# A change to a kernel

A Trainium2 kernel in raw Bass. Each change is traced through the code before it is run; then its result is given, and at the end why.

## The inputs

From the reference program:

~~~python
D_MODEL = 2048
BATCH = 1
SEQ = 256
DEPTH = 1
CTX_LEN = 256
GRID_W = 64
CHUNK = 128
EPS = 1e-6
ADA_CHUNKS = 6
R_HEADS = 8
R_DK = 64
R_DV = 128
R_QK = R_HEADS * R_DK
R_WIDTH = R_HEADS * R_DV
ROPE_BASE = 10000.0
M_HEADS = 4
M_DK = 128
M_DV = 256
M_QK = M_HEADS * M_DK
M_WIDTH = M_HEADS * M_DV
M_CONV = 3
M_N_GATES = 2 * 2 * M_HEADS
P_HEADS = 8
P_NKEYS = 128
P_EXPERTS = P_NKEYS * P_NKEYS
P_DQ = 256
P_TOPK = 16
P_BLOCK = 128
IN_SPLITS = (R_QK, R_QK, R_WIDTH, R_WIDTH, M_QK, M_QK, M_WIDTH, M_WIDTH, M_N_GATES, D_MODEL, D_MODEL)
IN_COLS = 2 * R_QK + 2 * R_WIDTH + 2 * M_QK + 2 * M_WIDTH + M_N_GATES + 2 * D_MODEL
N_MEM = 256
NEG = -1e30
POOL_WINDOWS = (2, 4, 8, 16)
POOL_GROUPS = 4
POOL_GW = D_MODEL // 8
POOL_W = POOL_GROUPS * POOL_GW
SWA_CONFIGS = ((128, 1), (512, 4), (2048, 16))
SWA_GROUPS = 3
SWA_HPG = 4
SWA_HEADS = SWA_GROUPS * SWA_HPG
HEAD_DIM = 128
SWA_QKV = SWA_HEADS * HEAD_DIM
SWA_OUT = SWA_HPG * HEAD_DIM
BLK = 128
GLA_HEADS = 4
def setup_inputs(seed=0):
    out = dict(first_inputs(seed))
    for name, value in second_inputs(seed + 1).items():
        if name != "x":
            out[name + "_2"] = value
    return out
def setup_inputs(seed=0):
    import zlib
    import numpy as np
    out = dict(_drawn_inputs(seed))
    spreads = {}
    factors = {}
    for name, (base, spread) in spreads.items():
        noise = np.random.default_rng([zlib.crc32(name.encode()), seed]).standard_normal(out[name].shape)
        drawn = base * np.exp(spread * noise) if base else spread * noise
        out[name] = jnp.asarray(drawn.astype(out[name].dtype))
    for name, factor in factors.items():
        out[name] = (out[name] * factor).astype(out[name].dtype)
    return out
~~~

## The kernel

This version passes the check below. Parts that the changes do not touch are left out, as marked.

~~~python
from contextlib import ExitStack
import numpy as np
import concourse.bass as bass
from concourse import mybir
F32 = mybir.dt.float32
F32R = mybir.dt.float32r
U32 = mybir.dt.uint32
ALU = mybir.AluOpType
ACT = mybir.ActivationFunctionType
AX = mybir.AxisListType.X
ds = bass.ds
P = 128
T = 256
TB = T // P
D = 2048
KB = D // P
CG = 512
EPS = 1e-6
SLOTS = 4
TILE_K = 4
R_HEADS, R_DK, R_DV = 8, 64, 128
M_HEADS, M_DK, M_DV = 4, 128, 256
RQ, RK, RV, RG, MQ, MK, MV, MO, MG = 0, 512, 1024, 2048, 3072, 3584, 4096, 5120, 6144
GR, GM = 6160, 8208
# ... lines 25 to 28 left out
PEER_H, PEER_K, PEER_TOP = 8, 128, 16
HP = 2 * PEER_H
# ... lines 31 to 44 left out
        self.eng, self.sem, self.n, self.moved = eng, sem, 0, 0
# ... lines 46 to 50 left out
        self.first, self.per, self.moved = self.n, per, i * per
# ... lines 52 to 54 left out
def phase_semaphores(nc, ctx):
    held = []
    ctx.callback(nc.all_engine_barrier)
    ctx.callback(lambda: nc.clear_and_free_semaphores(held))
    def sem(name):
        held.append(nc.alloc_semaphore(name=name))
        return held[-1]
    return sem
# ... lines 63 to 103 left out
def rows_of(ap):
    return ap.rearrange("(r c) -> r c", c=P)
def tokens_of(ap):
    return ap.rearrange("(b p) d -> p b d", p=P)
def k_tile(w, s, cols):
    return w[s * TILE_K * P:(s + 1) * TILE_K * P, cols].rearrange("(k p) n -> p k n", p=P)
class WeightRing:
    def __init__(self, nc, ctx):
        self.tile = ctx.enter_context(nc.sbuf_tensor("weight_ring", [P, SLOTS, TILE_K, CG], F32))
        self.landed = [ctx.enter_context(nc.semaphore(f"weight_landed{s}")) for s in range(SLOTS)]
        self.used = ctx.enter_context(nc.semaphore("weight_used"))
        self.granted = ctx.enter_context(nc.semaphore("weight_slot_granted"))
        self.turn = 0
    def load(self, sp, s, src, turn):
        if not (isinstance(turn, int) and turn == 0):
            sp.wait_ge(self.used, (turn - 1) * SLOTS + (s + 1))
            sp.sem_inc(self.granted, 1)
        sp.dma_start(self.tile[:, s], src).then_inc(self.landed[s], 16)
    def load_turn(self, sp, sources, turn):
        for s in range(SLOTS):
            self.load(sp, s, sources[s], turn)
    def arrived(self, pe, s, turn):
        pe.wait_ge(self.landed[s], (turn + 1) * 16)
def turn_of(w, cols):
    return [k_tile(w, s, cols) for s in range(SLOTS)]
def gemm_token_major(pe, ring, pieces, lhs, outs, before, tb_done):
    n = len(pieces) * TILE_K
    last_tb = len(outs) - 1
    for tb, out in enumerate(outs):
        before(tb)
        for i, (slot, turn) in enumerate(pieces):
            if tb == 0:
                ring.arrived(pe, slot, turn)
            for kk in range(TILE_K):
                k = i * TILE_K + kk
                mm = pe.matmul(out, lhs(k, tb), ring.tile[:, slot, kk, :], start=(k == 0), stop=(k == n - 1))
            if tb == last_tb:
# ... lines 141 to 281 stand in the diff
        width = [TB if at is None else 2 * TB for _, at in CHUNKS]
        first_out = [sum(width[:c]) for c in range(N)]
        first_quarter = [sum(QUARTERS[:c]) for c in range(N)]
        OUT_BANKS, SUM_BANK = 5, 7
        out_bank = lambda q: ps[:, 2 + q % OUT_BANKS]
        ADA1, ADA2 = 2 * D // CG, 4 * D // CG
        assert sum(QUARTERS) == ADA2 * SLOTS
        COND_SLOTS, PIECES, ACCS = 4, 2, 4
        SUM_GROUPS, SUM_M = 4, 32
        PIECE_K = TILE_K // PIECES
        BY_SCALAR = 2
# ... lines 293 to 302 left out
        cond_bias, cond_rows = e.lat[:, 0, RG:RG + CG], e.lat[:, 1, RG:RG + CG]
        group_rows = lambda j: slice(SUM_M * j, SUM_M * j + ROWS_EACH)
        bias_zero = sem("cond_bias_zero")
        gate_rows, gates_out, gates_turned = e.lat[0:2 * N_GATES, 0, 0:2 * T], sem("gates_out"), sem("gates_turned")
# ... lines 307 to 309 left out
        x_summed, x_ready, ctx_ready = sem("h1_summed"), sem("h1_ready"), sem("ctx_h1_ready")
        pick_ready, pick_zero, gate_hi_ready, gate_lo_ready = sem("pick_ready"), sem("pick_zero"), sem("gate_hi_ready"), sem("gate_lo_ready")
        gates_kept = sem("gates_kept")
        rows_of_group = lambda ap, j: ap.rearrange("(r j n) -> j r n", n=CG, j=SUM_GROUPS)[j]
        blocks = lambda ap: ap.rearrange("p (b t) -> p b t", b=TB)
        x_lo, x_sum = (lambda k: e.hT_lo[:, :, k]), (lambda k: e.x[:, :, k * P:(k + 1) * P])
# ... lines 316 to 321 stand in the diff
                    g, s = divmod(q, SLOTS)
                    rows = k_tile(io["w_ada"][0], s, slice((g + ADA1) * CG, (g + ADA1 + 1) * CG))
                    for piece in range(PIECES * q, PIECES * (q + 1)):
                        at, first = piece % COND_SLOTS, piece % PIECES * PIECE_K
                        if piece >= COND_SLOTS:
                            sp.wait_ge(cond_used, piece - COND_SLOTS + 1)
                        sp.dma_start(cond_tile[:, at], rows[:, first:first + PIECE_K]).then_inc(cond_landed[at], 16)
                if m == BIAS_AT:
                    sp.wait_ge(bias_zero, 1)
                    for j in range(SUM_GROUPS):
                        sp.dma_start(cond_bias[group_rows(j)], rows_of_group(io["b_ada"][0, 2 * D:6 * D], j)).then_inc(cond_bias_in, 16)
                first = CHUNKS[c + 1][0] if c + 1 < N else GR
                ring.load(sp, t, k_tile(w_in, t, slice(first, first + CG)), base + c + 1)
            sp.wait_ge(cond_ready, 1)
            for j in range(SUM_GROUPS):
                sp.dma_start(rows_of_group(e.mod_rows[0], j), cond_rows[group_rows(j)]).then_inc(cond_stored, 16)
# ... lines 338 to 356 stand in the diff
                        half(k + 1)
            def columns(c):
                first, at_context = CHUNKS[c]
                if c == N - 1:
                    act.wait_ge(cond_done, ADA2 // SUM_GROUPS)
# ... lines 362 to 364 left out
                for j in range(width[c]):
                    if j < width[c] - 1:
                        act.wait_ge(tb_done, sum(width[:c]) - c + j + 1)
                    else:
                        act.wait_ge(split.free, split.free_after((c + 1) * SLOTS))
                    cols, at = (e.lat[:, j], first) if j < TB else (e.cxt[:, j - TB], at_context)
                    dst, src = cols[:, at:at + CG], out_bank(first_out[c] + j)
                    if first in (MV, MV + CG):
                        at += (first - MV) // M_DV
# ... lines 374 to 379 stand in the diff
                if m + 1 < SLOTS:
                    modulate((m + 1) * TILE_K)
                if m % SLOTS == 0 and m:
                    columns(m // SLOTS - 1)
                if m == SLOTS:
                    act.wait_ge(gates_in, 16)
                    act.activation(w_gate_hi, w_gate, ACT.Copy).then_inc(gate_hi_ready, 1)
            columns(N - 1)
        @block.gpsimd
        def _(pool):
            for m in range(TILES + 1):
                split.write_lo(pool, ring, (m % SLOTS, base + m // SLOTS), m)
                if m == 0:
                    pool.memset(pick[:], 0.0).then_inc(pick_zero, 1)
                    pool.wait_ge(pick_zero, 1)
                    pool.memset(pick[:, ROWS_EACH:ROWS_EACH + 1], 1.0).then_inc(pick_ready, 1)
                if m == SLOTS:
                    pool.wait_ge(gate_hi_ready, 1)
                    pool.tensor_tensor(w_gate_lo, w_gate, w_gate_hi, ALU.subtract).then_inc(gate_lo_ready, 1)
                if m == BIAS_AT - 1:
                    pool.wait_ge(split.free, split.free_after(CONTEXT * SLOTS))
                    pool.memset(cond_bias, 0.0).then_inc(bias_zero, 1)
        @block.tensor
        def _(pe):
            def lhs(k, j):
                if j < TB:
# ... lines 406 to 435 stand in the diff
                    for k in range(KB):
                        pe.matmul(ps[0:2 * N_GATES, 1, j * T:(j + 1) * T], w_gate_split[:, k].rearrange("p a n -> p (a n)"), hi(k),
                                  start=(k == 0), stop=(k == KB - 1), skip_group_check=True)
                        mm = pe.matmul(ps[0:N_GATES, 1, j * T:(j + 1) * T], w_gate_hi[:, k], lo(k), start=False, stop=(k == KB - 1), skip_group_check=True)
                mm.then_inc(gates_done, 1)
            def turn_gates():
                pe.wait_ge(gates_out, 1)
# ... lines 443 to 450 stand in the diff
                    gate_columns()
                if m == CONTEXT * SLOTS + 2:
                    turn_gates()
                for r in sums_after(m):
# ... lines 455 to 460 left out
        def _(dve):
            step = e.dve_step
            def sum_x(k):
                dve.tensor_scalar(x_sum(k), blocks(e.hT[:, k]), e.scale1[:, k, 0:1], e.ada[:, k, 0:1], ALU.mult, ALU.add).then_inc(x_summed, 1)
            def low_x(k):
                dve.wait_ge(h_out, k + 1)
                dve.tensor_tensor(x_lo(k), x_sum(k), blocks(e.hT_hi[:, k]), ALU.subtract).then_inc(x_ready, 1)
            def low_ctx(k):
                dve.wait_ge(ctx_out, k + 1)
                dve.tensor_tensor(e.chT_lo[k], e.ch_sum[k], e.chT_hi[:, k], ALU.subtract).then_inc(ctx_ready, 1)
            def quarter(q):
                g, s = divmod(q, SLOTS)
                so_far = ps[:, SUM_BANK]
                for piece in range(PIECES * q, PIECES * (q + 1)):
                    at = piece % COND_SLOTS
                    dve.wait_ge(cond_landed[at], (piece // COND_SLOTS + 1) * 16)
                    for kk in range(PIECE_K):
                        k = s * TILE_K + piece % PIECES * PIECE_K + kk
                        if k == KB - 1 and g >= ACCS:
                            dve.wait_ge(cond_done, g // SUM_GROUPS)
                        if k == 0:
                            x = dve.tensor_scalar(so_far, cond_tile[:, at, kk], e.cT[:, k, 0:1], None, ALU.mult)
                        else:
                            x = dve.scalar_tensor_tensor(so_far if k < KB - 1 else cond_acc[g % ACCS], cond_tile[:, at, kk], e.cT[:, k, 0:1], so_far,
                                                         ALU.mult, ALU.add)
                        if kk < PIECE_K - 1:
                            step(x)
                    x.then_inc(cond_used, 1)
# ... lines 489 to 505 stand in the diff
                quarter(q)
            dve.wait_ge(gates_turned, 1)
            dve.wait_ge(e.gate_bias_in, 16)
            both = ps[:, 1, 0:8 * N_GATES].rearrange("p (j a g) -> p j a g", j=4, a=2)
            step(dve.tensor_tensor(e.gates[:], both[:, :, 0], e.gate_bias[:].unsqueeze(1).to_broadcast([P, 4, N_GATES]), ALU.add))
            dve.tensor_tensor(e.gates[:], both[:, :, 1], e.gates[:], ALU.add).then_inc(gates_kept, 1)
# ... lines 512 to 518 stand in the diff
        if n >= skip:
            ring.load(sp, n % SLOTS, src, turn + n // SLOTS)
def pieces_of(first, count, turn):
    return [(n % SLOTS, turn + n // SLOTS) for n in range(first, first + count)]
def used_after(tiles, turn):
    return turn * SLOTS + tiles
class WeightSplit:
    HALF = TILE_K // 2
    def __init__(self, nc, ctx, sem, name):
        self.hi, self.lo = (ctx.enter_context(nc.sbuf_tensor(f"{name}_{part}", [P, 4, self.HALF, CG], F32R)) for part in ("hi", "lo"))
        self.hi_ready, self.first_ready, self.free = sem(f"{name}_hi_ready"), sem(f"{name}_first_ready"), sem(f"{name}_free")
    def place(self, slot, h):
        return (2 * slot + h) % 4
    def free_after(self, tiles):
        return tiles * 2 + 4
    def write_hi(self, act, ring, piece, m):
        slot, turn = piece
        ring.arrived(act, slot, turn)
        for h in range(2):
            act.wait_ge(self.free, m * 2 + (h + 1))
            act.activation(self.hi[:, self.place(slot, h)], ring.tile[:, slot, h * self.HALF:(h + 1) * self.HALF], ACT.Copy).then_inc(self.hi_ready, 1)
    def write_lo(self, pool, ring, piece, m, halves=(0, 1)):
        slot, _ = piece
        for h in halves:
            at = self.place(slot, h)
            pool.wait_ge(self.hi_ready, m * 2 + (h + 1))
            pool.tensor_tensor(self.lo[:, at], ring.tile[:, slot, h * self.HALF:(h + 1) * self.HALF], self.hi[:, at],
                               ALU.subtract).then_inc(ring.used if h else self.first_ready, 1)
def gemm_split(pe, ring, split, pieces, m, lhs, banks, wait_free, tb_done):
    n = len(pieces) * TILE_K
    for t, (slot, turn) in enumerate(pieces):
        for h in range(2):
            at = split.place(slot, h)
            if h == 0:
                pe.wait_ge(split.first_ready, m + (t + 1))
            else:
                pe.wait_ge(ring.used, turn * SLOTS + (slot + 1))
            for tb, out in enumerate(banks):
# ... lines 557 to 564 left out
                if tb == len(banks) - 1:
                    mm.then_inc(split.free, 1)
                elif t == len(pieces) - 1 and h == 1:
                    mm.then_inc(tb_done, 1)
# ... lines 569 to 587 left out
def phase_first_block(nc, e):
    ring, ps, io, lat, cxt = e.ring, e.ps, e.io, e.lat, e.cxt
    with ExitStack() as ctx:
        sem = phase_semaphores(nc, ctx)
        sb = lambda name, shape, dt=F32: ctx.enter_context(nc.sbuf_tensor(name, shape, dt))
# ... lines 593 to 595 left out
        split, M0 = e.split, e.split_tiles
        base, w_in = ring.turn, io["w_in"][0]
# ... lines 598 to 600 left out
        N = N_COLS + 2 * N_OUT
# ... lines 602 to 617 left out
        X, Y, V, U = 4, 5, 6, 7
# ... lines 619 to 621 left out
        turned = mix[:, 0:4096].rearrange("p (f a t) -> p f a t", a=2, t=T)
# ... lines 623 to 635 left out
        J, R, H = 2 * TB, 2 * M_HEADS, M_HEADS
        ew = mix[:, 0:2048].rearrange("p (i j t) -> p i j t", i=2, t=T)
        M = mix[0:R, 2048:2560].rearrange("p (d t) -> p d t", d=2)
# ... lines 639 to 651 left out
        PER_SLOT = 3
# ... lines 653 to 686 left out
        cols_out, out_done = sem("block_cols_out"), sem("block_out_done")
# ... lines 688 to 692 left out
        centred, squared, var_ready, root_ready, normed = sem("hn_centred"), sem("hn_squared"), sem("hn_var"), sem("hn_root"), sem("hn_normed")
# ... lines 694 to 702 left out
        block = ctx.enter_context(nc.Block())
# ... lines 704 to 713 left out
        def _(sp):
# ... lines 715 to 741 left out
        def _(pool):
            for m in range(1, SLOTS_ALL):
                split.write_lo(pool, ring, (m % SLOTS, base + m // SLOTS), M0 + m)
        @block.tensor
        def _(pe):
            def lhs(m, k, tb):
                c = m // SLOTS
                if c < Y0:
                    return e.h_split(k, tb)
                if c < W0:
                    return y_hi[:, k, tb], y_lo[:, k, tb]
                return m_hi(k)[:, tb], m_lo(k)[:, tb]
            def dense(m):
                c, t = divmod(m, SLOTS)
                g, first, count = group_of(m)
# ... lines 757 to 761 left out
                for h, tb in ((0, 0), (1, 0), (0, 1), (1, 1)) if last else ((0, 0), (0, 1), (1, 0), (1, 1)):
# ... lines 763 to 772 left out
                    for kk in range(split.HALF):
                        k = t * TILE_K + h * split.HALF + kk
                        hi, lo = lhs(m, k, tb)
# ... lines 776 to 1299 left out
        act.activation(ps_row, t, ACT.Square, accum_out=ss[:, j:j + 1]).then_inc(squares, 1)
# ... lines 1301 to 1314 left out
    ring, ps, io, TOP = e.ring, e.ps, e.io, PEER_TOP
    with ExitStack() as ctx:
        sem = phase_semaphores(nc, ctx)
        sb = lambda name, shape, dt=F32: ctx.enter_context(nc.sbuf_tensor(name, shape, dt))
        base, N, NB = ring.turn, HP * PEER_K // CG, CG // P
# ... lines 1320 to 1342 left out
        ss, rstd = sb("ss2", [P, TB]), sb("rstd2", [P, TB])
# ... lines 1344 to 1348 left out
        half, half_f = sb("pair_half", [P, 2, R_PICKS], U32), sb("pair_half_f", [P, 2, R_PICKS])
# ... lines 1350 to 1363 left out
        g_pre, xn = mem[0], (h2[:, 0], up[:, 0])
# ... lines 1365 to 1369 left out
        var_ready, root_ready = sem("var2_ready"), sem("root2_ready")
        h2_ready, turned, turned_out = sem("h2_ready"), sem("h2_turned"), sem("h2_turned_out")
# ... lines 1372 to 1379 left out
        rows_spread, rows_out, x2_ready, x2_squared, xf_ready, xf_squared = sem("tail_rows_spread"), sem("tail_rows_out"), sem("x2_ready"), sem("x2_squared"), sem("xf_ready"), sem("xf_squared")
        x2_var, x2_root, bank_summed = sem("x2_var_ready"), sem("x2_root_ready"), sem("bank_summed")
        rows_in, xn_ready, xn_turned, hi_out, lo_out = sem("tail_rows_in"), sem("pre_xn_ready"), sem("pre_xn_turned"), sem("pre_hi_out"), sem("pre_lo_out")
# ... lines 1383 to 1398 left out
        block = ctx.enter_context(nc.Block())
# ... lines 1400 to 1861 left out
def phase_second_projection(nc, e):
    ring, ps, io, p2 = e.ring, e.ps, e.io, e.p2
    with ExitStack() as ctx:
        sem = phase_semaphores(nc, ctx)
        sb = lambda name, shape, dt=F32: ctx.enter_context(nc.sbuf_tensor(name, shape, dt))
        split, base, w_in = e.split2, ring.turn, io["w_in_2"][0]
        CHUNKS = SECOND_CHUNKS
        N, GATE0 = len(CHUNKS), CHUNKS.index(S_GATE)
# ... lines 1870 to 1886 left out
        H, DV, C = 4, 256, 64
# ... lines 1888 to 1915 left out
        cols_out, gate_out = sem("in2_cols_out"), sem("in2_gate_out")
# ... lines 1917 to 1925 left out
        gla_squared, var_ready, root_ready = sem("gla_squared"), sem("gla_var"), sem("gla_root")
        pooled, pooled_out, mix_done, mixed_ready = sem("pooled"), sem("pooled_out"), sem("mix_done"), sem("mixed_ready")
        block = ctx.enter_context(nc.Block())
# ... lines 1929 to 1954 left out
        def _(pool):
            split.write_lo(pool, ring, (0, base), 0, halves=(1,))
            pool.memset(qpad[:], 0.0).then_inc(pad_zero, 1)
            for m in range(1, SLOTS_ALL + 1):
                split.write_lo(pool, ring, (m % SLOTS, base + m // SLOTS), m)
        @block.tensor
        def _(pe):
            X, Y, V, U = 4, 5, 6, 7
# ... lines 1963 to 2118 left out
        def _(act):
            X, Y, U = 4, 5, 7
# ... lines 2121 to 2209 left out
        def _(dve):
            step = e.dve_step
            Y, V, U = 5, 6, 7
# ... lines 2213 to 2371 left out
def phase_second_merge(nc, e):
    ring, ps, io, p2 = e.ring, e.ps, e.io, e.p2
    with ExitStack() as ctx:
        sem = phase_semaphores(nc, ctx)
        sb = lambda name, shape: ctx.enter_context(nc.sbuf_tensor(name, shape, F32))
        split, M0, base, N = e.split2, e.split2_tiles, ring.turn, D // CG
        pad_to_line(nc, ctx, "pad_merge2")
        sig = sb("gate2", [P, 2, TB, CG])
        parts, ss, rstd = sb("ss5_parts", [P, TB, N]), sb("ss5", [P, TB]), sb("rstd5", [P, TB])
        turned, hi_out, lo_out, taken = sem("m2_turned"), sem("m2_hi_out"), sem("m2_lo_out"), sem("m2_banks_taken")
# ... lines 2382 to 2384 left out
        post_in, squares, var_ready, root_ready = sem("g_post_in"), sem("squares5"), sem("var5_ready"), sem("root5_ready")
        x_back, out_ready, stored = sem("x_back"), sem("out_ready"), sem("stored")
        w_in = io["w_in_2"][0]
# ... lines 2388 to 2402 left out
        ALL, PAIRS = len(table), 3
        assert ALL % SLOTS == 0
        ended = {m + 1: g for m, (g, t, count, _) in enumerate(table) if t == count - 1}
        out_bank = lambda g, tb: ps[:, 2 * (g % PAIRS) + tb]
# ... lines 2407 to 2412 left out
        Y_HI, Y_LO = SQ, SQ + YB * P
# ... lines 2414 to 2432 left out
        block = ctx.enter_context(nc.Block())
        @block.sync
        def _(sp):
# ... lines 2436 to 2460 left out
        def _(pool):
            for m in range(1, ALL):
                split.write_lo(pool, ring, (m % SLOTS, base + m // SLOTS), M0 + m)
        @block.tensor
        def _(pe):
            def turn(fill):
# ... lines 2467 to 2472 left out
                for a in range(2):
                    for tb in range(TB):
                        at, k = (a * TB + tb) * P, 2 * fill + a
                        src = p2[:, tb, y_at[k]:y_at[k] + P] if fill < FILLS_Y else merged[:, tb, (k - YB) * P:(k - YB + 1) * P]
                        tr = pe.transpose(ps[:, 6 + fill % 2, at:at + P], src, e.ident[:])
                tr.then_inc(turned, 1)
            def dense(m):
                slot = m % SLOTS
# ... lines 2481 to 2486 left out
                for h, tb in ((0, 0), (1, 0), (0, 1), (1, 1)) if last else ((0, 0), (0, 1), (1, 0), (1, 1)):
# ... lines 2488 to 2496 left out
                    for kk in range(split.HALF):
                        k = k0 + h * split.HALF + kk
                        hi, lo = (block_of(Y_HI, k, tb), block_of(Y_LO, k, tb)) if of_y else e.h_split(k, tb)
                        out, w_hi, w_lo = out_bank(g, tb), split.hi[:, at, kk], split.lo[:, at, kk]
# ... lines 2501 to 2513 left out
        def _(act):
# ... lines 2515 to 2550 left out
        def _(dve):
# ... lines 2552 to 2602 left out
            for tb in range(TB):
# ... lines 2604 to 2611 left out
                for n in range(N):
                    dve.scalar_tensor_tensor(piece(o, tb, n), piece(o, tb, n), rstd[:, one], piece(x_again, tb, n), ALU.mult, ALU.add).then_inc(out_ready, 1)
# ... lines 2614 to 2616 left out
def pad_to_line(nc, ctx, name):
    gap = -next_place(nc) % LINE
    if gap:
        ctx.enter_context(nc.sbuf_tensor(name, [P, gap // 4], F32))
def next_place(nc):
    return -(-nc.sbuf_base // 32) * 32
def build(nc, io, out):
    with ExitStack() as ctx:
        sb = lambda name, shape, dt=F32: ctx.enter_context(nc.sbuf_tensor(name, shape, dt))
        rounded = lambda name, shape, at: nc.alloc_sbuf_tensor_at(name, shape, F32R, offset=at)
        sem = lambda name: ctx.enter_context(nc.semaphore(name))
        e = Shared()
        e.io, e.out = io, out
        e.ps = ctx.enter_context(nc.psum_tensor("banks", [P, 8, CG], F32))
        pad_to_line(nc, ctx, "pad_ring")
        e.ring = WeightRing(nc, ctx)
# ... lines 2633 to 2635 left out
        e.hT = sb("h_T", [P, KB, T])
        e.ident = sb("identity", [P, P])
        e.cols_a, e.cols_b = sb("cols_a", [P, P]), sb("cols_b", [P, 92])
        e.cT, e.ada, e.scale1 = sb("cond_T", [P, KB, 2]), sb("modulation_cols", [P, 2 * KB, 2]), sb("modulation_scale", [P, KB, 2])
# ... lines 2640 to 2642 left out
        e.dve_step = Steps(nc.vector, sem("dve_steps"))
# ... lines 2644 to 2651 left out
        with ExitStack() as block1:
# ... lines 2653 to 2658 left out
            e.split_tiles = 0
            with ExitStack() as proj:
                chT_at = next_place(nc)
                e.chT = proj.enter_context(nc.sbuf_tensor("ctx_h_T", [P, KB, T], F32))
# ... lines 2663 to 2670 stand in the diff
        e.split2 = WeightSplit(nc, ctx, sem, "block2_weights")
        phase_peer(nc, e)
        with ExitStack() as block2:
            sb2 = lambda name, shape: block2.enter_context(nc.sbuf_tensor(name, shape, F32))
            p2_at = next_place(nc)
# ... lines 2676 to 2689 left out
    io = {
        name: nc.dram_tensor(name, a.shape, mybir.dt.from_np(a.dtype), kind="ExternalInput").ap() for name, a in arrays.items()}
# ... lines 2692 to 2695 left out
~~~

## The check

Each version is built for the chip and then run in the instruction-level simulator with its race detector on. The run must end, and the outputs must be finite and agree with the reference within bounds. A version can fail by a data race, a semaphore race, a deadlock, NaN or inf, wrong values, a read of memory that it has not written, or a refusal by the build. The simulator fills memory that was never written with NaN and refuses most reads of bytes that still belong to an earlier tile. The race detector takes semaphore waits and drains, with what follows from them, as order. Queue order serves between TensorE's matmuls and transposes, except in the row-tile case below; on another engine it does not order a compute instruction's write after an earlier compute instruction's read, whatever the distance. It also counts as data races, when nothing orders them, two engines on one PSUM bank and 32-partition quadrant, reads included; two matmuls from different row tiles of one tiling mode into one bank and quadrant; and two Pool instructions in which different Q7 cores both read or both write the same 16 partitions, the cores being counted from each operand's start partition. A wait on an engine's compute instruction covers its earlier compute instructions. Most reads of SBUF or PSUM bytes last written under another tensor's name are refused, padding included.

## Change 1, to the kernel above

~~~diff
--- before.py
+++ after.py
@@ -141,141 +141,52 @@
                 mm.then_inc(ring.used, 1)
         if tb != last_tb:
             mm.then_inc(tb_done, 1)
-def phase_modulation(nc, e):
-    ring, ps = e.ring, e.ps
-    with ExitStack() as ctx:
-        sb = lambda name, shape: ctx.enter_context(nc.sbuf_tensor(name, shape, F32))
-        sem = phase_semaphores(nc, ctx)
-        rows_a = sb("rows_a", [P, P])
-        rows_b = sb("rows_b", [92, P])
-        raw, xn = e.cxt[:, :, 0:D], e.lat[:, 1, 0:TB * D].rearrange("p (b d) -> p b d", b=TB)
-        TILE_M = 32
-        cond_wide = sb("cond_wide", [P, KB, TILE_M])
-        ss = sb("square_sums", [P, 4])
-        rstd = sb("rstd", [P, 4])
-        rows_in, x_in, ctx_in = sem("rows_in"), sem("x_in"), sem("ctx_in")
-        silu_done, rows_turned, cols_ready, wide_zero = sem("silu_done"), sem("rows_turned"), sem("cols_ready"), sem("wide_zero")
-        squares, var_ready, root_ready, xn_ready = sem("squares"), sem("var_ready"), sem("root_ready"), sem("xn_ready")
-        rows_out, cond_turned = sem("cond_rows_out"), sem("cond_turned")
-        x_turned, x_out, ada_ready = sem("x_turned"), sem("x_turned_out"), sem("ada_ready")
-        HALVES, QUARTERS = 2, D // CG
-        ADA1, TILES = HALVES * KB // SLOTS, HALVES * KB
-        cond_rows = e.lat[:, 0, 0:HALVES * CG].rearrange("p (h n) -> p h n", h=HALVES)
-        assert QUARTERS == TILE_K and QUARTERS * TILE_M == P
-        normed = [xn[:, 0], xn[:, 1], raw[:, 0], raw[:, 1]]
-        X_FROM = 10
-        block = ctx.enter_context(nc.Block())
-        @block.sync
-        def _(sp):
-            for i in range(TILES):
-                k, half = divmod(i, HALVES)
-                ring.load(sp, i % SLOTS, e.io["w_ada"][0][k * P:(k + 1) * P, half * D:(half + 1) * D].rearrange("p (j n) -> p j n", n=CG), i // SLOTS)
-            ring.load_turn(sp, turn_of(e.io["w_in"][0], slice(RK, RK + CG)), ADA1)
-        @block.scalar
-        def _(act):
-            io = e.io
-            for dst, vec in ((rows_b[0:16], io["c"][0]), (rows_b[16:32], io["c_ctx"]), (rows_b[56:72], io["g_pre_2"][0]),
-                             (rows_b[72:88], io["g_mem_2"][0]), (rows_b[88:92], io["b_alpha_2"][0]),
-                             (rows_a[0:96], io["b_ada"][0]), (rows_a[96:112], io["norm1_g"][0]),
-                             (rows_a[112:128], io["norm2_g"][0])):
-                act.dma_start(dst, rows_of(vec)).then_inc(rows_in, 16)
-            act.dma_start(rows_b[32:56], io["m_conv"][0].rearrange("j (r c) -> (j r) c", c=P)).then_inc(rows_in, 16)
-            act.dma_start(e.ident[:], io["k_ident"]).then_inc(rows_in, 16)
-            act.dma_start(e.x[:], tokens_of(io["x"][0])).then_inc(x_in, 16)
-            act.dma_start(raw, tokens_of(io["ctx"][0])).then_inc(ctx_in, 16)
-            act.wait_ge(rows_in, 160)
-            act.activation(rows_b[0:32], rows_b[0:32], ACT.Silu).then_inc(silu_done, 1)
-            act.wait_ge(x_in, 16)
-            act.wait_ge(ctx_in, 16)
-            for j, t in enumerate((e.x[:, 0], e.x[:, 1], raw[:, 0], raw[:, 1])):
-                if j:
-                    act.wait_ge(squares, j)
-                act.activation(xn[:, 0], t, ACT.Square, accum_out=ss[:, j:j + 1]).then_inc(squares, 1)
-            act.wait_ge(var_ready, 1)
-            act.activation(rstd[:], rstd[:], ACT.Sqrt).then_inc(root_ready, 1)
-            for k in range(KB):
-                act.wait_ge(x_turned, k + 1)
-                bank = ps[:, 4 + k % 2]
-                act.activation(e.hT[:, k], bank[:, 0:T], ACT.Copy)
-                act.activation(e.chT[:, k], bank[:, T:2 * T], ACT.Copy).then_inc(x_out, 1)
-            e.split.write_hi(act, ring, (0, ADA1), 0)
-        @block.vector
-        def _(dve):
-            step = e.dve_step
-            dve.memset(cond_wide[:], 0.0).then_inc(wide_zero, 1)
-            dve.wait_ge(rows_turned, 1)
-            step(dve.tensor_copy(e.cols_b[:], ps[:, 6, 0:92]))
-            dve.wait_ge(wide_zero, 1)
-            pair = ps[:, 6, 0:32].rearrange("p (v k) -> p k v", v=2)
-            dve.tensor_copy(cond_wide[:, :, 0:2], pair).then_inc(cols_ready, 1)
-            step(dve.tensor_copy(e.cT[:], pair))
-            dve.wait_ge(rows_turned, 2)
-            step(dve.tensor_copy(e.cols_a[:], ps[:, 7, 0:P]))
-            dve.wait_ge(squares, 4)
-            dve.tensor_scalar(rstd[:], ss[:], 1.0 / D, EPS, ALU.mult, ALU.add).then_inc(var_ready, 1)
-            dve.wait_ge(root_ready, 1)
-            step(dve.reciprocal(rstd[:], rstd[:]))
-            for j, t in enumerate((e.x[:, 0], e.x[:, 1], raw[:, 0], raw[:, 1])):
-                dve.tensor_scalar(normed[j], t, rstd[:, j:j + 1], None, ALU.mult).then_inc(xn_ready, 1)
-            for half in range(HALVES):
-                dve.wait_ge(ring.used, TILES - HALVES + half + 1)
-                dve.tensor_copy(cond_rows[:, half], ps[:, half]).then_inc(rows_out, 1)
-            for half in range(HALVES):
-                n = slice(half * KB, (half + 1) * KB)
-                dve.wait_ge(cond_turned, half + 1)
-                step(dve.tensor_tensor(e.ada[:, n].rearrange("p (j i) v -> p j i v", j=QUARTERS),
-                                       ps[:, 6 + half].rearrange("p (i j m) -> p j i m", j=QUARTERS, m=TILE_M)[:, :, :, 0:2],
-                                       e.cols_a[:, n].rearrange("p (j i) -> p j i", j=QUARTERS).unsqueeze(3).to_broadcast([P, QUARTERS, CG // P, 2]), ALU.add))
-            dve.scalar_tensor_tensor(e.scale1[:], e.ada[:, KB:2 * KB], 1.0,
-                                     e.cols_a[:, 96:112].unsqueeze(2).to_broadcast([P, KB, 2]),
-                                     ALU.add, ALU.mult).then_inc(ada_ready, 1)
-            dve.wait_ge(ada_ready, 1)
-        @block.tensor
-        def _(pe):
-            pe.sem_inc(e.split.free, e.split.free_after(0))
-            pe.wait_ge(rows_in, 160)
-            pe.wait_ge(silu_done, 1)
-            pe.transpose(ps[:, 6, 0:92], rows_b[:], e.ident[0:92, 0:92]).then_inc(rows_turned, 1)
-            pe.transpose(ps[:, 7, 0:P], rows_a[:], e.ident[:]).then_inc(rows_turned, 1)
-            pe.wait_ge(cols_ready, 1)
-            for i in range(TILES):
-                k, half = divmod(i, HALVES)
-                ring.arrived(pe, i % SLOTS, i // SLOTS)
-                for j in range(QUARTERS):
-                    at = slice(j * TILE_M, (j + 1) * TILE_M)
-                    mm = pe.matmul(ps[at, half], cond_wide[:, k], ring.tile[:, i % SLOTS, j], start=(k == 0), stop=(k == KB - 1),
-                                   tile_position=(0, j * TILE_M))
-                mm.then_inc(ring.used, 1)
-                f = i - X_FROM
-                if 0 <= f < KB:
-                    if f == 0:
-                        pe.wait_ge(xn_ready, 4)
-                    if f >= 2:
-                        pe.wait_ge(x_out, f - 1)
-                    for j in range(4):
-                        tr = pe.transpose(ps[:, 4 + f % 2, j * P:(j + 1) * P], normed[j][:, f * P:(f + 1) * P], e.ident[:])
-                    tr.then_inc(x_turned, 1)
-            for half in range(HALVES):
-                pe.wait_ge(rows_out, half + 1)
-                for i in range(CG // P):
-                    tr = pe.transpose(ps[:, 6 + half, i * P:(i + 1) * P], cond_rows[:, half, i * P:(i + 1) * P], e.ident[:])
-                tr.then_inc(cond_turned, 1)
-    ring.turn += ADA1
-def phase_projection(nc, e):
+def phase_opening(nc, e):
     ring, ps, io = e.ring, e.ps, e.io
     with ExitStack() as ctx:
         sem = phase_semaphores(nc, ctx)
         sb = lambda name, shape, dt=F32: ctx.enter_context(nc.sbuf_tensor(name, shape, dt))
         tb_done, cols_out, gates_in, gates_done = sem("tb_done"), sem("cols_out"), sem("gates_in"), sem("gates_done")
         split = e.split
-        cond_tile = sb("cond_ring", [P, 4, TILE_K // 2, CG])
         w_gate = e.lat[:, 0, 0:KB * N_GATES].rearrange("p (k n) -> p k n", n=N_GATES)
         w_gate_split = sb("w_gate_split", [P, KB, 2, N_GATES], F32R)
         w_gate_hi, w_gate_lo = w_gate_split[:, :, 0], w_gate_split[:, :, 1]
-        w_in, base = io["w_in"][0], ring.turn
+        w_in = io["w_in"][0]
+        cond_at = next_place(nc)
+        cond_tile = sb("cond_ring", [P, 4, TILE_K // 2, CG])
+        early = lambda name, shape, at: nc.alloc_sbuf_tensor_at(name, shape, F32, offset=cond_at + at)
+        raw, xn = e.cxt[:, :, 0:D], e.lat[:, 1, 0:TB * D].rearrange("p (b d) -> p b d", b=TB)
+        TILE_M = 32
+        rows_a, rows_b = early("rows_a", [P, P], 0), early("rows_b", [92, P], 512)
+        cond_wide = early("cond_wide", [P, KB, TILE_M], 1024)
+        ss, rstd = early("square_sums", [P, 4], 3072), early("rstd", [P, 4], 3104)
+        rows_in, x_in, ctx_in = sem("rows_in"), sem("x_in"), sem("ctx_in")
+        silu_done, rows_turned, cols_ready, wide_zero = sem("silu_done"), sem("rows_turned"), sem("cols_ready"), sem("wide_zero")
+        squares, var_ready, root_ready, xn_ready = sem("squares"), sem("var_ready"), sem("root_ready"), sem("xn_ready")
+        stage_out, stage_turned, stage_ready = sem("stage_rows_out"), sem("stage_turned"), sem("stage_ready")
+        x_turned, x_out, ctx_turned_out, ada_used = sem("x_turned"), sem("x_turned_out"), sem("ctx_turned_out"), sem("ada_used")
+        stage_rows = e.lat[:, 0, 2 * CG:4 * CG].rearrange("p (h n) -> p h n", h=2)
+        normed = [xn[:, 0], xn[:, 1], raw[:, 0], raw[:, 1]]
+        STAGES = KB // TILE_K
+        PAIRS = KB // 2
+        ADA_TILES = STAGES * PAIRS
+        OPENING = STAGES * (PAIRS + 1)
+        X_FROM, X_PER = 4, 4
+        PIECES_FROM = 3
+        assert OPENING % SLOTS == 0 and 4 * TILE_M == P
+        ada_before = lambda i: i - i // (PAIRS + 1)
+        is_weight = lambda i: i % (PAIRS + 1) == PAIRS
+        base = ring.turn + OPENING // SLOTS - 1
+        ada_landed = [sem(f"ada_landed{s}") for s in range(SLOTS)]
+        ada_turn = lambda i: sum(1 for n in range(i % SLOTS, i + 1, SLOTS) if not is_weight(n))
+        assert ring.turn == 0 and all((s * (PAIRS + 1) + PAIRS) % SLOTS == s for s in range(STAGES))
+        bank_of = lambda s: ps[:, s % 2]
+        turned_of = lambda s: ps[:, 6 + s % 2].rearrange("p (i k a m) -> p k a i m", k=2, a=2, m=TILE_M)
+        ada_of = lambda s: e.ada[:].rearrange("p (a b i) v -> p b a i v", a=2, b=STAGES)[:, s]
+        bias_of = lambda s: e.cols_a[:, 0:2 * KB].rearrange("p (a b i) -> p b a i", a=2, b=STAGES)[:, s].unsqueeze(3).to_broadcast([P, 2, TILE_K, 2])
         CHUNKS = ((RK, 0), (RV, 512), (RV + CG, 1024), (MK, 1536), (MV, 2048), (MV + CG, 2560), (MQ, None), (RQ, None))
         CONTEXT, GATES_AT = 6, 3
-        QUARTERS = (8, 10, 10, 10, 10, 10, 6, 0)
+        QUARTERS = (2, 12, 12, 12, 11, 11, 4, 0)
         N = len(CHUNKS)
         BIAS_AT = CONTEXT * SLOTS + 4
         TILES = N * SLOTS
@@ -316,6 +227,24 @@
         block = ctx.enter_context(nc.Block())
         @block.sync
         def _(sp):
+            sp.dma_start(e.x[:], tokens_of(io["x"][0])).then_inc(x_in, 16)
+            sp.dma_start(raw, tokens_of(io["ctx"][0])).then_inc(ctx_in, 16)
+            for i in range(OPENING):
+                s, k = divmod(i, PAIRS + 1)
+                before, slot = i - SLOTS, i % SLOTS
+                if before >= 0 and is_weight(before):
+                    sp.wait_ge(ring.used, base * SLOTS + before // (PAIRS + 1) + 1)
+                elif before >= 0:
+                    sp.wait_ge(ada_used, ada_before(before) + 1)
+                if before >= 0:
+                    sp.sem_inc(ring.granted, 1)
+                if is_weight(i):
+                    sp.dma_start(ring.tile[:, slot], k_tile(w_in, s, slice(RK, RK + CG))).then_inc(ring.landed[slot], 16)
+                else:
+                    for kk in range(2):
+                        rows = io["w_ada"][0][(2 * k + kk) * P:(2 * k + kk + 1) * P, 0:2 * D]
+                        sp.dma_start(ring.tile[:, slot, 2 * kk:2 * kk + 2], rows.rearrange("p (a n) -> p a n", a=2)[:, :, s * CG:(s + 1) * CG]).then_inc(ada_landed[slot], 16)
+            sp.wait_ge(ada_used, ADA_TILES)
             for m in range(TILES):
                 c, t = divmod(m, SLOTS)
                 for q in quarters_of(m):
@@ -338,19 +267,42 @@
             sp.wait_ge(cond_stored, 16 * SUM_GROUPS)
         @block.scalar
         def _(act):
+            for dst, vec in ((rows_b[0:16], io["c"][0]), (rows_b[16:32], io["c_ctx"]), (rows_b[56:72], io["g_pre_2"][0]),
+                             (rows_b[72:88], io["g_mem_2"][0]), (rows_b[88:92], io["b_alpha_2"][0]),
+                             (rows_a[0:96], io["b_ada"][0]), (rows_a[96:112], io["norm1_g"][0]),
+                             (rows_a[112:128], io["norm2_g"][0])):
+                act.dma_start(dst, rows_of(vec)).then_inc(rows_in, 16)
+            act.dma_start(rows_b[32:56], io["m_conv"][0].rearrange("j (r c) -> (j r) c", c=P)).then_inc(rows_in, 16)
+            act.dma_start(e.ident[:], io["k_ident"]).then_inc(rows_in, 16)
+            act.wait_ge(rows_in, 160)
+            act.activation(rows_b[0:32], rows_b[0:32], ACT.Silu).then_inc(silu_done, 1)
+            act.wait_ge(x_in, 16)
+            act.wait_ge(ctx_in, 16)
+            for j, t in enumerate((e.x[:, 0], e.x[:, 1], raw[:, 0], raw[:, 1])):
+                if j:
+                    act.wait_ge(squares, j)
+                act.activation(xn[:, 0], t, ACT.Square, accum_out=ss[:, j:j + 1]).then_inc(squares, 1)
+            act.wait_ge(var_ready, 1)
+            act.activation(rstd[:], rstd[:], ACT.Sqrt).then_inc(root_ready, 1)
+            for k in range(KB):
+                act.wait_ge(x_turned, k + 1)
+                act.activation(e.hT[:, k], ps[:, 4 + k % 2, 0:T], ACT.Copy).then_inc(x_out, 1)
             act.dma_start(e.gate_bias[:], io["m_gate_bias"][0].rearrange("a b c -> (a b c)").partition_broadcast(P)).then_inc(e.gate_bias_in, 16)
             act.dma_start(w_gate, w_in[:, MG:MG + N_GATES].rearrange("(k p) n -> p k n", p=P)).then_inc(gates_in, 16)
+            act.wait_ge(ctx_turned_out, KB)
             def modulate_x(k):
-                if k < BY_SCALAR:
+                s, kk = divmod(k, TILE_K)
+                if kk < BY_SCALAR:
                     act.activation(x_sum(k), blocks(e.hT[:, k]), ACT.Identity, scale=e.scale1[:, k, 0:1], bias=e.ada[:, k, 0:1])
                 else:
-                    act.wait_ge(x_summed, k - BY_SCALAR + 1)
+                    act.wait_ge(x_summed, s * (TILE_K - BY_SCALAR) + kk - BY_SCALAR + 1)
                 act.activation(e.hT_hi[:, k], e.hT[:, k], ACT.Identity, scale=e.scale1[:, k, 0:1], bias=e.ada[:, k, 0:1]).then_inc(h_out, 1)
             def modulate_ctx(k):
                 scale, shift = e.scale1[:, k, 1:2], e.ada[:, k, 1:2]
                 act.activation(e.ch_sum[k], e.chT[:, k], ACT.Identity, scale=scale, bias=shift)
                 act.activation(e.chT_hi[:, k], e.chT[:, k], ACT.Identity, scale=scale, bias=shift).then_inc(ctx_out, 1)
             def modulate(first):
+                act.wait_ge(stage_ready, first // TILE_K + 1)
                 for k in range(first, first + TILE_K, 2):
                     for half in (modulate_x, modulate_ctx):
                         half(k)
@@ -374,6 +326,7 @@
                         dst = cols[:, at:at + 2 * V_STRIDE].rearrange("p (h e) -> p h e", e=V_STRIDE)[:, :, 0:M_DV]
                         src = src.rearrange("p (h e) -> p h e", e=M_DV)
                     act.activation(dst, src, ACT.Copy).then_inc(cols_out, 1)
+            split.write_hi(act, ring, (0, base), 0)
             modulate(0)
             for m in range(TILES):
                 split.write_hi(act, ring, ((m + 1) % SLOTS, base + (m + 1) // SLOTS), m + 1)
@@ -406,30 +359,52 @@
                     return e.h_split(k, j)
                 cols = slice((j - TB) * P, (j - TB + 1) * P)
                 return e.chT_hi[:, k, cols], e.chT_lo[k][:, cols]
+            def dense_piece(m, h, j):
+                c, t = divmod(m, SLOTS)
+                at, q = split.place(t, h), first_out[c] + j
+                if j == 0 and h == 0:
+                    pe.wait_ge(split.first_ready, m + 1)
+                elif j == 0:
+                    pe.wait_ge(ring.used, (base + c) * SLOTS + t + 1)
+                if c == 0 and j in (0, TB):
+                    pe.wait_ge(x_ready if j == 0 else ctx_ready, t * TILE_K + (h + 1) * split.HALF)
+                if t == 0 and h == 0 and q >= OUT_BANKS:
+                    pe.wait_ge(cols_out, q - OUT_BANKS + 1)
+                for kk in range(split.HALF):
+                    k = t * TILE_K + h * split.HALF + kk
+                    (hi, lo), w_hi, w_lo = lhs(k, j), split.hi[:, at, kk], split.lo[:, at, kk]
+                    pe.matmul(out_bank(q), hi, w_hi, start=(k == 0), stop=False, skip_group_check=True)
+                    pe.matmul(out_bank(q), hi, w_lo, start=False, stop=False, skip_group_check=True)
+                    mm = pe.matmul(out_bank(q), lo, w_hi, start=False, stop=(k == KB - 1), skip_group_check=True)
+                if j == width[c] - 1:
+                    mm.then_inc(split.free, 1)
+                elif t == SLOTS - 1 and h == 1:
+                    mm.then_inc(tb_done, 1)
             def dense(m):
-                c, t = divmod(m, SLOTS)
                 for h in range(2):
-                    at = split.place(t, h)
-                    if h == 0:
-                        pe.wait_ge(split.first_ready, m + 1)
-                    else:
-                        pe.wait_ge(ring.used, (base + c) * SLOTS + t + 1)
-                    for j in range(width[c]):
-                        q = first_out[c] + j
-                        if c == 0 and j in (0, TB):
-                            pe.wait_ge(x_ready if j == 0 else ctx_ready, t * TILE_K + (h + 1) * split.HALF)
-                        if t == 0 and h == 0 and q >= OUT_BANKS:
-                            pe.wait_ge(cols_out, q - OUT_BANKS + 1)
-                        for kk in range(split.HALF):
-                            k = t * TILE_K + h * split.HALF + kk
-                            (hi, lo), w_hi, w_lo = lhs(k, j), split.hi[:, at, kk], split.lo[:, at, kk]
-                            pe.matmul(out_bank(q), hi, w_hi, start=(k == 0), stop=False, skip_group_check=True)
-                            pe.matmul(out_bank(q), hi, w_lo, start=False, stop=False, skip_group_check=True)
-                            mm = pe.matmul(out_bank(q), lo, w_hi, start=False, stop=(k == KB - 1), skip_group_check=True)
-                        if j == width[c] - 1:
-                            mm.then_inc(split.free, 1)
-                        elif t == SLOTS - 1 and h == 1:
-                            mm.then_inc(tb_done, 1)
+                    for j in range(width[m // SLOTS]):
+                        dense_piece(m, h, j)
+            def ada_tile(s, k):
+                i = s * (PAIRS + 1) + k
+                pe.wait_ge(ada_landed[i % SLOTS], 32 * ada_turn(i))
+                for kk in range(2):
+                    for a in range(2):
+                        j = 2 * kk + a
+                        mm = pe.matmul(ps[j * TILE_M:(j + 1) * TILE_M, s % 2], cond_wide[:, 2 * k + kk], ring.tile[:, i % SLOTS, j],
+                                       start=(k == 0), stop=(k == PAIRS - 1), tile_position=(0, j * TILE_M))
+                mm.then_inc(ada_used, 1)
+            def turn_x(f):
+                if f >= 2:
+                    pe.wait_ge(x_out, f - 1)
+                    pe.wait_ge(ctx_turned_out, f - 1)
+                for j in range(4):
+                    tr = pe.transpose(ps[:, 4 + f % 2, j * P:(j + 1) * P], normed[j][:, f * P:(f + 1) * P], e.ident[:])
+                tr.then_inc(x_turned, 1)
+            def turn_stage(s):
+                pe.wait_ge(stage_out, s + 1)
+                for i in range(TILE_K):
+                    tr = pe.transpose(ps[:, 6 + s % 2, i * P:(i + 1) * P], stage_rows[:, s % 2, i * P:(i + 1) * P], e.ident[:])
+                tr.then_inc(stage_turned, 1)
             def gate_columns():
                 pe.wait_ge(gate_lo_ready, 1)
                 for j, (hi, lo) in enumerate(((lambda k: e.hT_hi[:, k], lambda k: e.hT_lo[:, :, k]), (lambda k: e.chT_hi[:, k], lambda k: e.chT_lo[k]))):
@@ -443,8 +418,38 @@
                 for j in range(2 * TB):
                     tr = pe.transpose(ps[:, 1, j * 2 * N_GATES:(j + 1) * 2 * N_GATES], gate_rows[:, j * P:(j + 1) * P], e.ident[0:2 * N_GATES, 0:2 * N_GATES])
                 tr.then_inc(gates_turned, 1)
+            pe.sem_inc(split.free, split.free_after(0))
+            pe.sem_inc(ring.used, base * SLOTS)
+            for landed in ring.landed:
+                pe.sem_inc(landed, 16 * base)
+            pe.wait_ge(rows_in, 160)
+            pe.wait_ge(silu_done, 1)
+            pe.transpose(ps[:, 6, 0:92], rows_b[:], e.ident[0:92, 0:92]).then_inc(rows_turned, 1)
+            pe.transpose(ps[:, 7, 0:P], rows_a[:], e.ident[:]).then_inc(rows_turned, 1)
+            pe.wait_ge(cols_ready, 1)
+            opening_pieces = [(s, h, j) for s in range(STAGES - 1) for h in range(2) for j in range(2 * TB)]
+            for n in range(ADA_TILES):
+                s, k = divmod(n, PAIRS)
+                ada_tile(s, k)
+                for f in range((n - X_FROM) * X_PER, (n - X_FROM + 1) * X_PER):
+                    if 0 <= f < KB:
+                        if f == 0:
+                            pe.wait_ge(xn_ready, 4)
+                        turn_x(f)
+                if s and k == 0:
+                    turn_stage(s - 1)
+                p = n - PAIRS - PIECES_FROM
+                if p >= 0:
+                    if p == 0:
+                        pe.wait_ge(x_out, KB)
+                        pe.wait_ge(ctx_turned_out, KB)
+                    dense_piece(*opening_pieces[p])
+            turn_stage(STAGES - 1)
+            for p in range(ADA_TILES - PAIRS - PIECES_FROM, len(opening_pieces)):
+                dense_piece(*opening_pieces[p])
             for m in range(TILES):
-                dense(m)
+                if m >= STAGES - 1:
+                    dense(m)
                 if m == 0:
                     pe.wait_ge(pick_ready, 1)
                 if m == CONTEXT * SLOTS - 1:
@@ -489,17 +494,45 @@
                     dve.wait_ge(cond_used, piece + 1)
                 if s == SLOTS - 1:
                     dve.sem_inc(cond_summed, 1)
-            sum_x(BY_SCALAR)
+            dve.memset(cond_wide[:], 0.0).then_inc(wide_zero, 1)
+            dve.wait_ge(rows_turned, 1)
+            step(dve.tensor_copy(e.cols_b[:], ps[:, 6, 0:92]))
+            dve.wait_ge(wide_zero, 1)
+            pair = ps[:, 6, 0:32].rearrange("p (v k) -> p k v", v=2)
+            dve.tensor_copy(cond_wide[:, :, 0:2], pair).then_inc(cols_ready, 1)
+            step(dve.tensor_copy(e.cT[:], pair))
+            dve.wait_ge(rows_turned, 2)
+            step(dve.tensor_copy(e.cols_a[:], ps[:, 7, 0:P]))
+            dve.wait_ge(squares, 4)
+            dve.tensor_scalar(rstd[:], ss[:], 1.0 / D, EPS, ALU.mult, ALU.add).then_inc(var_ready, 1)
+            dve.wait_ge(root_ready, 1)
+            step(dve.reciprocal(rstd[:], rstd[:]))
+            for j, t in enumerate((e.x[:, 0], e.x[:, 1], raw[:, 0], raw[:, 1])):
+                dve.tensor_scalar(normed[j], t, rstd[:, j:j + 1], None, ALU.mult).then_inc(xn_ready, 1)
             for k in range(KB):
-                low_x(k)
-                if k % 2:
-                    for n in range(k + 2, min(k + 4, KB)):
-                        sum_x(n)
-                    low_ctx(k - 1)
+                dve.wait_ge(x_turned, k + 1)
+                dve.tensor_copy(e.chT[:, k], ps[:, 4 + k % 2, T:2 * T]).then_inc(ctx_turned_out, 1)
+            dve.wait_ge(x_out, KB)
+            for s in range(STAGES):
+                dve.wait_ge(ada_used, (s + 1) * PAIRS)
+                dve.tensor_copy(stage_rows[:, s % 2], bank_of(s)).then_inc(stage_out, 1)
+                dve.wait_ge(stage_turned, s + 1)
+                step(dve.tensor_tensor(ada_of(s), turned_of(s)[:, 0, :, :, 0:2], bias_of(s), ALU.add))
+                step(dve.tensor_tensor(ada_of(s), turned_of(s)[:, 1, :, :, 0:2], ada_of(s), ALU.add))
+                here = slice(s * TILE_K, (s + 1) * TILE_K)
+                dve.scalar_tensor_tensor(e.scale1[:, here], e.ada[:, KB + s * TILE_K:KB + (s + 1) * TILE_K], 1.0,
+                                         e.cols_a[:, 96 + s * TILE_K:96 + (s + 1) * TILE_K].unsqueeze(2).to_broadcast([P, TILE_K, 2]),
+                                         ALU.add, ALU.mult).then_inc(stage_ready, 1)
+                dve.wait_ge(stage_ready, s + 1)
+                first = s * TILE_K
+                for k in range(first + BY_SCALAR, first + TILE_K):
+                    sum_x(k)
+                for k in range(first, first + TILE_K, 2):
+                    low_x(k)
+                    low_x(k + 1)
                     low_ctx(k)
-                if k % TILE_K == TILE_K - 1:
-                    quarter(k // TILE_K)
-            for q in range(KB // TILE_K, ADA2 * SLOTS):
+                    low_ctx(k + 1)
+            for q in range(ADA2 * SLOTS):
                 if q == first_quarter[CONTEXT] + GATES_AT:
                     dve.wait_ge(gates_done, 1)
                     dve.tensor_copy(gate_rows, ps[0:2 * N_GATES, 1]).then_inc(gates_out, 1)
@@ -512,7 +545,7 @@
             dve.wait_ge(cond_done, ADA2 // SUM_GROUPS)
             dve.wait_ge(cond_bias_in, 16 * SUM_GROUPS)
             dve.tensor_tensor(cond_rows, ps[:, 0], cond_bias, ALU.add).then_inc(cond_ready, 1)
-    ring.turn += N
+    ring.turn += base - ring.turn + N
     e.split_tiles += N * SLOTS
 def load_tiles(sp, ring, sources, turn, skip=0):
     for n, src in enumerate(sources):
@@ -2663,8 +2696,7 @@
                 e.chT_hi = rounded("ctx_h_T_hi", [P, KB, T], chT_at)
                 late = [(tb, at + j * T) for at, width in ((4 * CG, 3 * CG), (10 * CG + LAT_PAD, CG)) for tb in range(TB) for j in range(width // T)]
                 e.chT_lo, e.ch_sum = ([t[:, tb, at:at + T] for tb, at in late] for t in (e.lat_split, e.lat))
-                phase_modulation(nc, e)
-                phase_projection(nc, e)
+                phase_opening(nc, e)
             phase_first_block(nc, e)
         e.kv = sb("mem_kv", [P, TB, 2 * MEM_W])
         e.split2_at = next_place(nc)
~~~

### Trace

1. Hunks in order.
- First hunk: `phase_modulation` goes and `phase_projection` becomes `phase_opening`. `rows_a`, `rows_b`, `cond_wide`, `ss` and `rstd` are placed over `cond_ring`. New semaphores are `stage_*`, `ctx_turned_out`, `ada_used` and `ada_landed`. `base` = 0 + 36/4 − 1 = 8, and `QUARTERS` changes.
- Sync hunk: x and ctx loads, 36 opening ring loads, then a wait on `ada_used` 32.
- Scalar hunk: row loads, Silu, squares and Sqrt, then a copy of `ps[:, 4 + k % 2, 0:T]` into `e.hT`. The `x_summed` count changes and `modulate` waits on `stage_ready`.
- Next hunk: `write_hi` of tile 0 moves in front of `modulate(0)`.
- Tensor hunks: `dense_piece`, `ada_tile` (banks 0/1), `turn_x` (banks 4/5), `turn_stage` (banks 6/7), pre-increments of `ring.used` and `landed`, and an interleaved loop.
- Vector hunk: the modulation prologue, a copy of `ps[:, 4 + k % 2, T:2 * T]` into `e.chT`, the stage loop, and all quarters afterwards.
- Last hunks: `ring.turn` ends at 16, and the two phase calls become one.

2. Build-time checks. 2+12+12+12+11+11+4+0 = 64 = `ADA2 * SLOTS` = 16·4. OPENING = 36 and 36 % 4 = 0. The weight loads are i = 8, 17, 26, 35, with slots 0, 1, 2, 3, equal to s, so both asserts hold. The old turn was 8 + 8 = 16, the same as the new one. The early tensors end at byte 3120, inside the 16384 bytes of `cond_ring` (4·2·512·4), at offsets 0, 512, 1024, 3072 and 3104 without overlap.

3. Aliasing under `cond_ring`. Can a cond DMA land on a live early tensor? The first such DMA follows `sp.wait_ge(ada_used, ADA_TILES)`. The last `cond_wide` read is the matmul that raises `ada_used` to 32. `ss` and `rstd` are read by vector instructions that end in `xn_ready`, and TensorE waits `xn_ready` 4 at n = 4, before tile 31. The row transposes stand earlier on TensorE. Each cond read follows a DMA written under the name `cond_ring`. That wait closes it.

4. Ring reuse in the opening.
- i = 4: before = 0, wait `ada_used` ≥ 1.
- i = 8: before = 4, `ada_used` ≥ 5.
- i = 12: before = 8 is a weight tile, `ring.used` ≥ 32 + 0 + 1 = 33, raised by Pool's `write_lo` of m = 0 after the pre-increment of 32.
- i = 13: before = 9, `ada_before` = 8, `ada_used` ≥ 9.
- i = 35: before = 31, 31 − 3 = 28, `ada_used` ≥ 29.

For `ada_turn`, slot 0 at i = 12 counts n = 0, 4, 12 (8 is a weight), giving 3, so the wait is 96 with two DMAs of 16 per load. `landed[0]` gets 128 from TensorE plus 16 from the DMA, and `arrived` at turn 8 waits 144, the full sum. The counts agree.

5. Can i = 12 stall for ever? It needs `write_hi` of tile 0, which on ScalarE follows `act.wait_ge(ctx_turned_out, KB)`. All 16 `turn_x` calls are issued at n = 4..7 (f = 0–3 up to 12–15). Those tiles are i = 4..7, which depend only on `ada_used`. TensorE first needs i = 12 at n = 11 (s = 1, k = 3). The stall resolves.

6. Banks 4 and 5 after each transpose group. `turn_x(f)` writes four 128-column blocks over all 128 partitions of bank 4 + f % 2 and ends with `tr.then_inc(x_turned, 1)`. There are now two readers:
- ScalarE: `act.wait_ge(x_turned, k + 1)`, then `act.activation(e.hT[:, k], ps[:, 4 + k % 2, 0:T], ACT.Copy).then_inc(x_out, 1)`.
- VectorE: `dve.wait_ge(x_turned, k + 1)`, then `dve.tensor_copy(e.chT[:, k], ps[:, 4 + k % 2, T:2 * T]).then_inc(ctx_turned_out, 1)`.

The removed code made both copies on ScalarE, so the bank had one reader engine.

7. Does anything order the two reads of step 6?
- k = 0, bank 4: both engines wait only for `x_turned` ≥ 1. ScalarE's previous wait is `var_ready`, raised by a vector instruction before the copy. VectorE's previous cross-engine wait is `root_ready`, raised by a scalar instruction before the copy. Neither covers the other engine's read.
- k = 7, bank 5: `x_turned` ≥ 8 follows `pe.wait_ge(x_out, 6)` and `pe.wait_ge(ctx_turned_out, 6)`, which cover only k ≤ 5.
- k = 15, bank 5: the waits cover k ≤ 13.

`dve.wait_ge(x_out, KB)` and `act.wait_ge(ctx_turned_out, KB)` stand after the loops, too late for any pair. Columns 0:256 and 256:512 of fp32 make up the same 2 KiB bank, and both reads span all four quadrants. The Trainium skill, "PSUM — Partial Sum Buffer", states that a ScalarE read and a VectorE read on one bank and quadrant collide even on disjoint columns. The check counts that pair as a data race. The fault is present at k = 0 and at every later k.

8. Anything earlier? Bank 7: the transpose of `rows_a` is read after `rows_turned` 2, while VectorE reads bank 6, a different bank. The memset of `cond_wide` is covered by `wide_zero` before the copy into columns 0:2. The Square outputs into `xn[:, 0]` are chained by `squares`, and VectorE's overwrite follows `squares` 4. `ada_tile` writes four column tiles at row position 0, each in its own quadrant of bank 0, with `start` at k = 0 only. These accesses are all ordered, so the first unordered pair is the one in step 7.

9. Later places.
- `turn_stage(0)` overwrites bank 6 after `stage_out` 1, a vector increment later than the prologue reads.
- `ada_tile(2, 0)` restarts bank 0 at n = 16, after `turn_stage(0)` waited `stage_out` 1 at n = 8.
- `turn_stage(2)` at n = 24 waits `stage_out` 3, which follows the stage 0 reads of bank 6.
- Dense pieces use banks 2–5 and start at n = 11, behind `x_out` 16 and `ctx_turned_out` 16.
- Piece 8 (tile 1) is issued at n = 19 and needs i = 17 and stage 1, which is turned at n = 16.
- `x_summed` for k = 2, 3, 6, 15 gives 1, 2, 3, 8, matching two `sum_x` calls per stage.
- The stage sum adds the kk = 0 and kk = 1 partials, and `turned_of` maps column i·128 + kk·64 + a·32 + m correctly.
- `quarters_of` and `sums_after` are left out.

10. Weighing. The printed asserts hold, and no cycle of waits turned up. The unordered ScalarE and VectorE reads of bank 4, released by the same `x_turned` value, are missing an order on every schedule and come early, at the first `turn_x`. The forecast is a data race in the form of a PSUM bank conflict.

Verdict before the run: it fails with a data race (chance of passing: 3 in 100).

### Result

The version failed with a data race.

~~~text
PsumBankConflict: PSUM bank conflict (core 0): Activation READ(banks) and the earlier DVE READ(banks) both use PSUM bank 4, partitions 0-31, and nothing orders them: the earlier instruction is DVE instruction #12 and engine Activation is only synchronized with DVE instructions through #11.
Prior Instruction I-2899 : DVE TensorCopy wait:S[x_turned]>=1 out=[dt.float32@ctx_h_T_set:[[4096, 128], [1, 256]]] in=[dt.float32@banks_set+2304:[[4096, 128], [1, 256]]]  update:S[ctx_turned_out]++1
Current Instruction I-581 : ACT Activation wait:S[x_turned]>=1 out=[dt.float32@h_T_set:[[4096, 128], [1, 256]]] in=[dt.float32@banks_set+2048:[[4096, 128], [1, 256]], 0, 1, 0] func=ActivationFunctionType.Copy  update:S[x_turned_out]++1
~~~

## Trying a fix

Step 7 found this fault: DVE I-2899 and Activation I-581 are the k = 0 copies of bank 4, both released by `x_turned` ≥ 1. Waiting on `x_out` before each vector copy orders every pair, bank 5 included, and keeps both engines copying.

~~~diff
--- before.py
+++ after.py
@@ -511,5 +511,5 @@
                 dve.tensor_scalar(normed[j], t, rstd[:, j:j + 1], None, ALU.mult).then_inc(xn_ready, 1)
             for k in range(KB):
-                dve.wait_ge(x_turned, k + 1)
+                dve.wait_ge(x_out, k + 1)
                 dve.tensor_copy(e.chT[:, k], ps[:, 4 + k % 2, T:2 * T]).then_inc(ctx_turned_out, 1)
             dve.wait_ge(x_out, KB)
~~~

`x_out` k + 1 is raised by the scalar read of the same bank, itself behind `x_turned` k + 1, so the vector read follows both transpose and scalar read. ScalarE does not wait for VectorE inside its loop, so no cycle arises. Before the bank's next turn TensorE waits on both counts. The remaining risk is a second fault hidden in the interleaved stages or in left-out lines; the recounted waits there hold, so a pass is likely. Chance of passing: 85 in 100.

The patched version passed the check.

The pass confirms that the missing order between the two copies of each transpose bank was the fault; the patched version was not run on a chip. The patch cures it and keeps the split over two engines. It gives up the overlap of two reads in one bank, which was never allowed, and any lead of VectorE over ScalarE; VectorE's copy k may still overlap ScalarE's copy k + 1 in the other bank. ScalarE does wait for VectorE inside its loop, through TensorE and `x_turned`, but for copy k only on vector copies up to k − 2, so there is still no cycle. The mirror cure is a wait on `ctx_turned_out` before each scalar copy. `dve.wait_ge(x_out, KB)` is now redundant.

## Why change 1 failed

The deciding rule is in the check and in the Trainium skill, "PSUM — Partial Sum Buffer": two engines on one bank and quadrant collide, read against read included. Before the change ScalarE made both copies, so each bank had one reader engine. By that page a chip is harmed too, with status 1004 and mostly wrong read data when the reads overlap (not run on a chip).

The trace in hindsight. Step 7 decided it, and it holds. Step 9 noted that `quarters_of` and `sums_after` are left out and rested nothing on them. The patched version differs from the failing one in a single wait and leaves the ring counts, the aliasing over `cond_ring` and the stage loop as they are, so its pass speaks for steps 3, 4 and the stage points of step 9, and no second fault showed behind the first.

To carry over. When the evacuation of a PSUM bank is moved in part to a second engine, check whether anything orders the two readers of the same bank and quadrant; that both wait on the producer does not by itself. Disjoint columns do not separate them; a different bank, a different quadrant or a wait between them does.
